# A change to a kernel

A Trainium2 kernel in raw Bass. Each change is traced through the code before it is run; then its result is given, and at the end why.

## The inputs

From the reference program:

~~~python
D_MODEL = 1024
BATCH = 1
SEQ = 128
DEPTH = 1
DEC_BATCH = 1
DEC_SEQ = 512
PAST_LEN = 128
GRID_W = 64
EPS = 1e-6
FOURIER_GROUPS = 8
FOURIER_GROUP_DIM = 128
FOURIER_DIM = FOURIER_GROUPS * FOURIER_GROUP_DIM
D_INNER = 2 * D_MODEL
HEAD_DIM = 64
N_HEADS = D_INNER // HEAD_DIM
N_GROUPS = 4
HEADS_PER_GROUP = N_HEADS // N_GROUPS
D_STATE = 128
GN = N_GROUPS * D_STATE
CONV_DIM = D_INNER + 2 * GN
CONV_W = 5
CHUNK = 128
COL_Z = FOURIER_DIM
COL_XBC = COL_Z + D_INNER
COL_DT = COL_XBC + CONV_DIM
COL_GATE = COL_DT + 2 * N_HEADS
D_IN_PROJ = COL_GATE + 2 * D_MODEL
PEER_HEADS = 8
N_KEYS = 128
N_EXPERTS = N_KEYS * N_KEYS
D_KEY = 256
HALF_KEY = D_KEY // 2
TOPK = 16
TOKEN_BLOCK = 128
kernel_name = 'hybrid_fnet_ssd_peer_diffusion_step'
_drawn_inputs = setup_inputs
def setup_inputs(seed: int = 0) -> dict:
    key = jax.random.key(seed)
    ks = jax.random.split(key, 32)
    f32 = jnp.float32
    nrm = lambda k, shape, s: jax.random.normal(k, shape, f32) * s
    dt0 = jnp.exp(jax.random.uniform(ks[14], (DEPTH, 2, N_HEADS), f32, np.log(1e-3), np.log(1e-1)))
    return {
        'x_prompt': nrm(ks[0], (BATCH, SEQ, D_MODEL), 1.0),
        'x_sample': nrm(ks[1], (DEC_BATCH, DEC_SEQ, D_MODEL), 1.0),
        'state_ssd': nrm(ks[2], (DEC_BATCH, DEPTH, 2, N_HEADS, HEAD_DIM, D_STATE), 0.1),
        'c': nrm(ks[3], (DEC_BATCH, D_MODEL), 1.0),
        'c_ctx': nrm(ks[4], (D_MODEL,), 1.0),
        'w_ada': nrm(ks[5], (DEPTH, D_MODEL, 6 * D_MODEL), 0.3 * D_MODEL ** -0.5),
        'b_ada': nrm(ks[6], (DEPTH, 6 * D_MODEL), 0.02),
        'norm_mix_pre': 1.0 + nrm(ks[7], (DEPTH, D_MODEL), 0.02),
        'norm_mix_post': 1.0 + nrm(ks[8], (DEPTH, D_MODEL), 0.02),
        'norm_ffn_pre': 1.0 + nrm(ks[9], (DEPTH, D_MODEL), 0.02),
        'norm_ffn_post': 1.0 + nrm(ks[10], (DEPTH, D_MODEL), 0.02),
        'w_in': nrm(ks[11], (DEPTH, D_MODEL, D_IN_PROJ), D_MODEL ** -0.5),
        'w_conv': nrm(ks[12], (DEPTH, CONV_W, CONV_DIM), CONV_W ** -0.5),
        'b_conv': nrm(ks[13], (DEPTH, CONV_DIM), 0.02),
        'a_log': jnp.log(jax.random.uniform(ks[15], (DEPTH, 2, N_HEADS), f32, 1.0, 16.0)),
        'dt_bias': dt0 + jnp.log(-jnp.expm1(-dt0)),
        'd_skip': 1.0 + nrm(ks[16], (DEPTH, 2, N_HEADS), 0.1),
        'ssd_norm': 1.0 + nrm(ks[17], (DEPTH, D_INNER), 0.02),
        'w_fourier': nrm(ks[18], (DEPTH, FOURIER_DIM, D_MODEL), FOURIER_DIM ** -0.5),
        'w_ssd_out': nrm(ks[19], (DEPTH, D_INNER, D_MODEL), D_INNER ** -0.5),
        'w_out': nrm(ks[20], (DEPTH, D_MODEL, D_MODEL), D_MODEL ** -0.5),
        'peer_query': nrm(ks[21], (DEPTH, D_MODEL, PEER_HEADS * D_KEY), D_MODEL ** -0.5),
        'peer_sub_keys': nrm(ks[22], (DEPTH, PEER_HEADS, 2, N_KEYS, HALF_KEY), HALF_KEY ** -0.5),
        'peer_u': nrm(ks[23], (DEPTH, N_EXPERTS, D_MODEL), D_MODEL ** -0.5),
        'peer_v': nrm(ks[24], (DEPTH, N_EXPERTS, D_MODEL), D_MODEL ** -0.5),
    }
def setup_inputs(seed=0):
    import zlib
    import numpy as np
    out = dict(_drawn_inputs(seed))
    spreads = {}
    factors = {'state_ssd': 3.555,
     'norm_mix_post': 4.766,
     'norm_ffn_post': 8.0,
     'd_skip': 2.868,
     'ssd_norm': 4.597}
    for name, (base, spread) in spreads.items():
        noise = np.random.default_rng([zlib.crc32(name.encode()), seed]).standard_normal(out[name].shape)
        drawn = base * np.exp(spread * noise) if base else spread * noise
        out[name] = __import__('jax').numpy.asarray(drawn.astype(out[name].dtype))
    for name, factor in factors.items():
        out[name] = (out[name] * factor).astype(out[name].dtype)
    return out
~~~

## The kernel

This version passes the check below. Parts that the changes do not touch are left out, as marked.

~~~python
from contextlib import ExitStack, contextmanager
import numpy as np
import concourse.bass as bass
from concourse import mybir
from concourse.bass import ds
F32 = mybir.dt.float32
BF16 = mybir.dt.bfloat16
U32 = mybir.dt.uint32
I32 = mybir.dt.int32
ACT = mybir.ActivationFunctionType
ALU = mybir.AluOpType
AX = mybir.AxisListType
P = 128
D = 1024
KT = D // P
# ... lines 16 to 21 left out
DI = HEADS * HD
# ... lines 23 to 27 left out
D_IN = COL_GATE + 2 * D
PH, TOPK, NKEY = 8, 16, 128
# ... lines 30 to 88 left out
def gates_before():
    at, done, s = {}, 0, 0
    places = [(name, i) for name in WITH if name[:2] != "WO" for i in range(4)]
    for name, i in places + [(name, i) for i in range(4) for name in ("WO0", "WO1")]:
        at[name, i] = []
        while done >= TOPK * (s + 1):
            at[name, i].append(s)
            s += 1
        done += WITH[name][i]
    return at, s, done
GATES, GATES_DONE, STEPS_DONE = gates_before()
PICKS = PH * TOPK
APART, WHOLE = (1, 2), (3, 4)
GATHERED = 3 * PICKS
U_SLOT = [k % 4 for k in range(PICKS + 32)] + [2 + k % 4 for k in range(PICKS + 32, GATHERED)]
V_SLOT = [k % 4 for k in range(GATHERED)]
def turns(slots):
    seen, number, before = {}, [], []
    for k, slot in enumerate(slots):
        before.append(seen.get(slot, (0, None))[1])
        seen[slot] = (seen.get(slot, (0, None))[0] + 1, k)
        number.append(seen[slot][0])
# ... lines 111 to 113 left out
APART_LEAD = 40
ASTEPS = 2 * PICKS + APART_LEAD
CTX_BESIDE = (5, 5, 5, 5, 4, 4, 0, 0)
APART_BESIDE = (0, 0, 0, 0, 0, 4, 8, 8)
APART_TOP_BESIDE = {3: 0, 5: 1, 7: 2}
APART_TOP_AT = {16 * n - 9: n for n in range(3, 2 * PH)}
APART_EARLY = 20
SOFTMAX_AT = 8
# ... lines 122 to 128 stand in the diff
NSLOT = 6
BLOCKS = ([("u", i) for i in FIRST_ORDER]
          + [blk for i in SECOND_ORDER for blk in (("v", i), ("u", HALF + i))]
          + [("v", HALF + i) for i in SECOND_ORDER])
B_SLOT = ([n % NSLOT for n in range(HALF)] + [n % NSLOT for n in range(2 * HALF)] + [n % NSLOT for n in range(HALF)])
B_TURN, B_BEFORE = turns(B_SLOT)
B_NUMBER = {blk: n for n, blk in enumerate(BLOCKS)}
U_ORDER = FIRST_ORDER + [HALF + i for i in SECOND_ORDER]
S_NUMBER = {i: n for n, i in enumerate(U_ORDER)}
def after_step(n):
# ... lines 139 to 146 stand in the diff
        step = after_step(n)
# ... lines 148 to 163 stand in the diff
BESIDE = {2: 3, 5: 4, 8: 5}
THIRDS = (0, 3, 6, KT)
COPY_AT = {u + 1: i for u, i in BESIDE.items()}
CONV_AT = {2: 2, 4: 3, 7: 4}
SILU_AT = {1: 0, 2: 1, 3: 2, 5: 3, 8: 4}
# ... lines 169 to 177 left out
class Chain:
    def __init__(self, eng, sem):
        self.eng, self.sem, self.n, self.marks = eng, sem, 0, 0
    def __call__(self, ins, wait=None):
        ins.then_inc(self.sem, 1)
        self.n, self.marks = self.n + 1, self.marks + 1
        if wait:
            wait(self.eng, self.sem, self.n)
        else:
            self.eng.wait_ge(self.sem, self.n)
    @contextmanager
    def loop(self, count, steps):
        start, before = self.n, self.marks
# ... lines 191 to 195 left out
def layer_kernel(nc, a, outs):
    y_out, st_out = outs
    with ExitStack() as ctx:
        def sb(name, shape, dt=F32):
            return ctx.enter_context(nc.sbuf_tensor(name, shape, dt))
        def sem(name):
            return ctx.enter_context(nc.semaphore(name))
        bank = [ctx.enter_context(nc.psum_tensor(f"bank{i}", [P, 512], F32)) for i in range(8)]
# ... lines 204 to 222 left out
        KB = 256
        arena = sb("arena", [P, 200 * KB])
        def at(kb, n):
            o = int(kb * KB)
            assert o + n <= 200 * KB, (kb, n)
            return arena[:, o:o + n]
# ... lines 229 to 235 left out
        x0 = at(92, NT * D).rearrange("p (t c) -> p t c", t=NT)
        pos0 = at(112, 4 * D).rearrange("p (t c) -> p t c", t=4)
        adar = at(52, 6 * D)
# ... lines 239 to 254 left out
        Us = [at(kb, NT * 512).rearrange("p (t c) -> p t c", t=NT) for kb in (92, 119.5)]
# ... lines 256 to 263 left out
        yTl = [at(kb, 4 * LAT).rearrange("p (k t) -> p k t", k=4) for kb in (158, 54, 64, 74)]
        a_c = at(186, D)
        a_l = at(142, 4 * D).rearrange("p (t c) -> p t c", t=4)
# ... lines 267 to 270 left out
        mix_c, x1_c, h2c = at(127.25, D), at(110, D), at(114, D)
        mix_l = at(68, 4 * D).rearrange("p (t c) -> p t c", t=4)
        x1_l = at(0, 4 * D).rearrange("p (t c) -> p t c", t=4)
        pos1 = at(142, 4 * D).rearrange("p (t c) -> p t c", t=4)
        rows = [[at(kb, D) for kb in two] for two in ((92, 84), (96, 88), (106, 158), (131.25, 162))]
        h2Tc = at(102, KT * P).rearrange("p (k t) -> p k t", k=KT)
        h2a = at(178, 2 * D).rearrange("p (t c) -> p t c", t=2)
        h2Tp = [at(kb, KT * 2 * P).rearrange("p (k t) -> p k t", k=KT) for kb in (52, 150)]
# ... lines 279 to 302 left out
        score_a = [at(kb, 2 * P) for kb in (*range(142, 150), *range(158, 162), 127.25, 128.25, 129.25, 130.25)]
        urow = [at(kb, D) for kb in (92, 96, 190, 194, 110, 114)]
        vrow = [at(kb, D) for kb in (166, 170, 174, 186)]
        pv_c, pv_a = at(135.25, D), [at(16, D), at(178, D)]
        tables_c = [at(125.75 + 0.5 * i, PICKS) for i in range(3)]
        tables_a = [at(kb, 2 * PICKS) for kb in (198, 199, 108)]
# ... lines 309 to 316 stand in the diff
            first = PICKS
            got = tables_c[which][:, n:n + count] if n < first else tables_a[which][:, n - first:n - first + count]
            return got.bitcast(I32) if which == 0 else got
        IDX, DTAB, WTAB = range(3)
        scratch = at(118, 6 * KB)
# ... lines 322 to 335 left out
        iota = shp[:, 6, :]
        S = {}
        def s(name):
            if name not in S:
                S[name] = sem(name)
            return S[name]
        NAMES = ("consts_in x_in pos_in w_free tm_full tm_free tr_full tr_free cond_ready ada_rows ada_done coef_ready "
                 "identb_ready x_ready ssq1 var1 std1 xn_ready wdt_in dt_full nega v_ready softp dA_ready cs_full "
                 "tmc_ready exps_ready tabs_ready ch_full ch_free conv_done silu_done cb_full cb_done h0_in "
                 "xd_ready st_full st_free cst_out eb_ready dAg_ready e_full e_done m_done yo_full y_full csb_ready csT_full csT_ready "
                 "y_free xD_ready d1_full d1_act d1_dve d2_act d2_full d2_free chm_in posm_in gt_used "
# ... lines 347 to 359 stand in the diff
        def wait_alone(eng, semaphore, value):
            eng.wait_ge(semaphore, value)
            if not isinstance(value, int):
                eng.sem_inc(s("waited"), 1)
        @block.sync
        def _(sp):
# ... lines 366 to 414 left out
            def slot_free(n):
# ... lines 416 to 421 left out
                elif name[0] == "Q":
                    sp.wait_ge(s("fq_full"), 8 * int(name[1]) + 8)
                elif who == "l" and name[:2] == "WO":
# ... lines 425 to 427 left out
            def load_tail(who, name):
# ... lines 429 to 431 left out
                src = {"Z": lambda: win[:, :, COL_Z + 512 * j:COL_Z + 512 * j + 512],
                       "FO": lambda: wf[:, :, wide],
                       "GA": lambda: win[:, :, COL_GATE + 512 * j:COL_GATE + 512 * j + 512],
                       "GB": lambda: win[:, :, COL_GATE + D + 512 * j:COL_GATE + D + 512 * j + 512],
# ... lines 436 to 469 left out
            def block_free(n):
                before = B_BEFORE[n]
                if before is None:
# ... lines 473 to 475 left out
                kind, i = BLOCKS[before]
                if kind == "u":
                    sp.wait_ge(s("s_full"), S_NUMBER[i] + 1)
                else:
                    sp.wait_ge(s("av_done"), i + 1)
            def load_block(n):
                kind, i = BLOCKS[n]
# ... lines 483 to 494 stand in the diff
        def _(pe):
            for nm in ("y_full",):
                pe.nop().then_inc(s(nm), 1)
            mm = nc.tensor.matmul
# ... lines 499 to 502 left out
            def ada_rows(n, slot, first=False):
# ... lines 504 to 507 left out
                for k in range(KT):
                    last = mm(bank[slot][0:2, :], cond[:, k, :], w[:, k, :], start=(k == 0), stop=(k == KT - 1))
# ... lines 510 to 520 left out
            def transpose_unit(u, blocks, bk=None):
                if not isinstance(u, int) or u >= 2:
                    pe.wait_ge(s("tr_free"), u - 1)
                b = bank[5 + (u % 2 if bk is None else bk)]
# ... lines 525 to 532 left out
            def xbc_tile(g, i, thirds=(0, 1, 2)):
# ... lines 534 to 542 left out
                for k in ks:
                    mm(bank[2][:, :], w[:, k, c0:c0 + P], hT[:, k, P:TOK], start=(k == 0), stop=(k == KT - 1),
# ... lines 545 to 547 left out
                for k in range(KT):
                    last = mm(bank[3][:, 0:P], w[:, k, c0:c0 + P], hT[:, k, 0:P],
# ... lines 550 to 557 left out
            for t in range(NT):
                for k in range(KT):
                    last = mm(bank[7][:, 64 * t:64 * t + 64], hT[:, k, t * P:(t + 1) * P], wdt[:, k, :],
# ... lines 561 to 565 left out
            for d in range(2):
                mm(b7[:, :, 32 * d:32 * d + 32], tri[d], dA[:, :, 32 * d:32 * d + 32], start=True, stop=True)
            mm(bank[0][:, 0:320], ones, dA.rearrange("p t h -> p (t h)"), start=True, stop=True).then_inc(s("cs_full"), 1)
            pe.wait_ge(s("identb_ready"), 1)
            def fourier_tile(q):
# ... lines 571 to 578 left out
                for k in range(KT):
                    last = mm(bank[2 + q % 2][:, :], hT[:, k, t * P:(t + 1) * P], w[:, k, :],
# ... lines 581 to 585 left out
            def scan_group(g, overlap):
# ... lines 587 to 598 left out
                for c in range(NT):
                    b = bank[4][:, c * P:(c + 1) * P] if c < 4 else bank[7][:, 0:P]
                    last = mm(b, BT[:, c * P:(c + 1) * P], CT[:, c * P:(c + 1) * P], start=True, stop=True)
                last.then_inc(s("cb_full"), 1)
                pe.wait_ge(s("tr_free"), g * XB_UNITS + T_XB + 7)
                for k, (d, c) in enumerate(STATES):
# ... lines 605 to 609 left out
                    mm(bank[k % 2][:, :], Btok[:, c, :], xd[:, k, :], start=True, stop=True).then_inc(s("st_full"), 1)
# ... lines 611 to 748 left out
            for j in range(4):
# ... lines 750 to 754 left out
                for i in range(4):
                    for k in range(KT):
                        last = mm(bank[j % 2][:, i * P:(i + 1) * P], w[:, k, i * P:(i + 1) * P], h2Tc[:, k, :],
# ... lines 758 to 760 left out
            for q4 in range(4):
                pe.wait_ge(s("ch_free"), 6 * NG + q4 + 1)
                for i in range(4):
                    hi = 4 * q4 + i
                    last = mm(bank[(2, 3, 4, 7)[q4]][:, i * P:(i + 1) * P], qTc[:, hi, :], keys[:, hi, :],
# ... lines 766 to 798 left out
            def out_of_tile(t):
                for j in range(2):
# ... lines 801 to 804 left out
                    for k in range(KT):
                        last = mm(bank[q % 5][:, :], rows_of(k), w[:, k, :], start=(k == 0), stop=(k == KT - 1))
# ... lines 807 to 818 left out
            def queries(half, pair):
# ... lines 820 to 826 left out
                for k in range(KT):
                    last = mm(bank[n % 4][:, 0:2 * P], w[:, k, c0:c0 + P], h2Tp[1 - pair][:, k, :],
                              start=(k == 0), stop=(k == KT - 1))
                last.then_inc(s("fq_full"), 1)
            def scores(h):
                for pair in range(2):
# ... lines 833 to 835 left out
                    for t in range(2):
                        for i in range(2):
                            last = mm(bank[4 + (2 * h + pair) % 4][:, (2 * t + i) * P:(2 * t + i + 1) * P],
# ... lines 839 to 856 left out
            def s_block(i):
                n, number = S_NUMBER[i], B_NUMBER["u", i]
                pe.wait_ge(b_in[B_SLOT[number]], 16 * B_TURN[number])
                if n >= 2:
                    pe.wait_ge(s("s_out"), n - 1)
                ut = blocks[B_SLOT[number]].rearrange("p (k j) -> p k j", k=KT)
                for k in range(KT):
                    last = mm(bank[4 + n % 2][:, 0:2 * P], ut[:, k, :], h2Tp[1][:, k, :], start=(k == 0), stop=(k == KT - 1))
                last.then_inc(s("s_full"), 1)
            def turn_tables():
                pe.wait_ge(s("gw_done"), 1)
                for w, table in enumerate((ij_w[0], ij_w[1], d_w)):
                    for t in range(2):
# ... lines 870 to 888 stand in the diff
                        last = mm(bank[2 * t + half][:, :], Aw[:, i % HALF, t * P:t * P + P], v[:, 512 * half:512 * half + 512],
                                  start=(i == 0), stop=(i == NKEY - 1), skip_group_check=True)
                last.then_inc(s("av_done"), 1)
            pe.wait_ge(s("fs_out"), 2 * PH)
            for n, i in enumerate(FIRST_ORDER):
                s_block(i)
                if n == 58:
# ... lines 896 to 909 stand in the diff
        def _(act):
            A = nc.scalar.activation
            ch = Chain(act, s("act"))
            act.wait_ge(s("consts_in"), 16 * len(CONSTS))
            A(cond[:], cond[:], ACT.Silu).then_inc(s("cond_ready"), 1)
            A(hrow[:, 0, :], hrow[:, 0, :], ACT.Exp).then_inc(s("nega"), 1)
            def take_ada(n):
                act.wait_ge(s("w_free"), n + 1)
                A(adar[0:2, 512 * n:512 * n + 512], bank[n % 2][0:2, :], ACT.Copy).then_inc(s("ada_rows"), 1)
# ... lines 919 to 921 left out
            for t in range(NT):
                act.wait_ge(s("x_ready"), t) if t else act.wait_ge(s("x_in"), 16 * NT)
                A(sq[:, t * D:(t + 1) * D], x0[:, t, :], ACT.Square, accum_out=stat[:, t:t + 1]).then_inc(s("ssq1"), 1)
# ... lines 925 to 938 left out
            def into_cin(g, i):
# ... lines 940 to 942 left out
                A(cin[:, i % 2, 2:130], bank[3][:, 0:P], ACT.Copy)
                A(cin[:, i % 2, 134:646], bank[2][:, :], ACT.Copy).then_inc(s("ch_free"), 1)
# ... lines 945 to 957 left out
            def take_fourier(q):
# ... lines 959 to 962 left out
                A(Us[j][:, t, :], bank[2 + q % 2][:, :], ACT.Copy).then_inc(s("tm_free"), 1)
            def scan_exps(g, overlap):
# ... lines 965 to 973 left out
                A(cbT[:, 0:4, :], bank[4][:, :].rearrange("p (t c) -> p t c", t=4), ACT.Copy)
                A(cbT[:, 4, :], bank[7][:, 0:P], ACT.Copy).then_inc(s("cb_done"), 1)
# ... lines 976 to 1010 left out
            def square(n, src, col, dst=None):
                if n >= 3:
                    act.wait_ge(s("sq_done"), n - 2)
                A(dump[n % 2] if dst is None else dst, src, ACT.Square, accum_out=stat[:, col:col + 1]).then_inc(s("sq_done"), 1)
# ... lines 1015 to 1020 left out
            def take_so(who, name):
                for i, t in enumerate(TILES[who]):
# ... lines 1023 to 1025 left out
                    take(Q[who, name] + i, gt[:, n % 4, 0:256], ACT.Copy, 256, scale=stat[:, 30 + t:31 + t])
# ... lines 1027 to 1041 left out
            def gates(item):
                act.wait_ge(s("u_used"), (item + 1) * TOPK)
                if item >= PH:
                    e, g_ = entries(DTAB, item * TOPK, TOPK), entries(WTAB, item * TOPK, TOPK)
                    A(e, e, ACT.Exp, accum_out=esum_a[:, item - PH:item - PH + 1])
                    A(g_, g_, ACT.Gelu_apprx_tanh).then_inc(s("ge_done"), 1)
                    return
                if item:
                    act.wait_ge(s("w_done"), item)
                A(ex, entries(DTAB, item * TOPK, TOPK), ACT.Exp, accum_out=esum)
                A(ge, dots[item % 2], ACT.Gelu_apprx_tanh).then_inc(s("ge_done"), 1)
# ... lines 1053 to 1058 left out
            def take_odd(f):
# ... lines 1060 to 1062 left out
                A(odds[f % 2], bank[f % 2][:, EVEN:LAT], ACT.Copy).then_inc(s("d2_act"), 1)
            for f in range(KT):
# ... lines 1065 to 1067 left out
                A(Pq[:, f % 2, 0:LAT], bank[5 + f % 2][:, :], ACT.Copy).then_inc(s("d1_act"), 1)
# ... lines 1069 to 1092 left out
            for i, t in enumerate(LAT4):
                take(Q["l", "FO0"] + i, a_out(t, slice(0, 512)), ACT.Copy)
            for j in range(4):
                act.wait_ge(s("ch_full"), 6 * NG + j + 1)
                A(qTc[:, 4 * j:4 * j + 4, :], bank[j % 2][:, :].rearrange("p (i t) -> p i t", i=4),
                  ACT.Copy).then_inc(s("ch_free"), 1)
            for u in range(4):
                act.wait_ge(s("sc_full"), u + 1)
                A(score_c[:, 512 * u:512 * u + 512], bank[(2, 3, 4, 7)[u]][:, :], ACT.Copy).then_inc(s("sc_free"), 1)
            for i, t in enumerate(LAT4):
                between("l", "FO1", i)
                take(Q["l", "FO1"] + i, a_out(t, slice(512, 1024)), ACT.Copy)
# ... lines 1105 to 1118 left out
            act.wait_ge(s("topk_done"), PH)
# ... lines 1120 to 1127 left out
            def take_h2(n):
                t = WO_ORDER[n]
                for h in range(2):
                    u = T_HL + 2 * n + h
                    act.wait_ge(s("tr_full"), u + 1)
                    A(h2Tp[t // 2 - (t % 2 == 0)][:, 4 * h:4 * h + 4, (t + 1) % 2 * P:((t + 1) % 2 + 1) * P],
                      bank[5 + u % 2][:, :].rearrange("p (k t) -> p k t", k=4), ACT.Copy).then_inc(s("tr_free"), 1)
# ... lines 1135 to 1148 left out
            def take_queries(half, pairs=(0, 1)):
                for pair in pairs:
# ... lines 1151 to 1154 left out
                    A(qTl[n % 8], bank[n % 4][:, 0:2 * P], ACT.Copy).then_inc(s("fq_out"), 1)
            def take_scores(h):
                act.wait_ge(s("fs_full"), 2 * h + 1)
                A(score_w[:, :, 256 * h:256 * h + 256], bank[4 + (2 * h) % 4][:, :].rearrange("p (t n) -> p t n", t=2),
                  ACT.Copy).then_inc(s("fs_out"), 1)
                act.wait_ge(s("fs_full"), 2 * h + 2)
                for t in range(2):
                    last = A(score_a[PH * t + h], bank[4 + (2 * h + 1) % 4][:, 256 * t:256 * t + 256], ACT.Copy)
                last.then_inc(s("fs_out"), 1)
            def tile_norm(n, src, out):
                ch(A(out, src, ACT.Square, accum_out=pstat[:, n, 0:1]))
                A(pstat[:, n, 1:2], pstat[:, n, 0:1], ACT.Sqrt, bias=eps[:], scale=1.0 / D).then_inc(s("pv_done"), 1)
# ... lines 1167 to 1176 left out
            for half in range(2, 2 * PH):
# ... lines 1178 to 1180 left out
                if half == 8:
                    for item in late:
                        gates(item)
            take_scores(PH - 1)
            def take_s(n, i):
                act.wait_ge(s("s_full"), n + 1)
                if i >= HALF:
                    act.wait_ge(s("av_done"), i - HALF + 1)
                elif i == 32:
                    act.wait_ge(s("topw_done"), 2 * PH)
                elif i == 48:
                    act.wait_ge(s("u_used"), PICKS + 30)
                A(Aw[:, i % HALF, :], bank[4 + n % 2][:, 0:2 * P], ACT.Gelu_apprx_tanh).then_inc(s("s_out"), 1)
            for n, i in enumerate(FIRST_ORDER):
                take_s(n, i)
                if n == 30:
                    act.wait_ge(s("vc_used"), PICKS)
                    tile_norm(0, pv_c, h2c)
# ... lines 1199 to 1201 left out
                for item in APART_GATES.get(("first", n), []):
                    gates(item)
                if n == 54:
                    store(0, 1)
            act.wait_ge(s("tw_full"), 1)
# ... lines 1207 to 1236 stand in the diff
            tile_norm(2, pv_a[1], scratch[:, 0:D])
            store(2, 3)
            act.wait_ge(s("av_done"), NKEY)
            for t in range(2):
                for half in range(2):
                    last = A(scratch[:, 512 * half:512 * half + 512], bank[2 * t + half][:, :], ACT.Square,
# ... lines 1243 to 1246 left out
            for t in range(2):
                act.wait_ge(s("pv_done"), 4 + t)
                A(pstat[:, 3 + t, 3:4], pstat[:, 3 + t, 1:2], ACT.Sqrt, bias=eps[:], scale=1.0 / D).then_inc(s("pv_done"), 1)
# ... lines 1250 to 1252 left out
        def _(pool):
            TT = nc.gpsimd.tensor_tensor
            with pool.Fori(0, NG) as g:
# ... lines 1256 to 1258 left out
                for k, (d, c) in enumerate(STATES):
                    if k < 4:
                        wait_alone(pool, s("tr_free"), g * XB_UNITS + T_XB + TURN.index(c) + 1)
                    TT(xd[:, k, :].rearrange("p (r w) -> p r w", r=HG), x8[c],
                       dtd[:, c, ds(g * HG + 32 * d, HG)].unsqueeze(2).broadcast_to([P, HG, HD]),
                       ALU.mult).then_inc(s("xd_ready"), 1)
                def decay_dt(u):
# ... lines 1266 to 1268 left out
                    TT(eb, eb, dt_[:, c, ds(g * HG + 32 + 4 * hq, 4)].unsqueeze(2).broadcast_to([P, 4, P]),
                       ALU.mult).then_inc(s("eb_ready"), 1)
                def x_skip(c):
                    wait_alone(pool, s("y_free"), g * NT + c + 1)
                    TT(xD.rearrange("p (r w) -> p r w", r=HG), x8[c],
                       dsum[:, ds(g * HG, HG)].unsqueeze(2).broadcast_to([P, HG, HD]),
                       ALU.mult).then_inc(s("xD_ready"), 1)
# ... lines 1276 to 1279 left out
            def u_row(k):
                if U_BEFORE[k] is not None:
# ... lines 1282 to 1285 left out
            def v_row(k):
                if V_BEFORE[k] is not None:
                    pool.wait_ge(s("vc_used"), V_BEFORE[k] + 1)
# ... lines 1289 to 1292 left out
            for j in range(CSTEPS):
                if j < PICKS:
                    if j % TOPK == 0:
                        pool.wait_ge(s("topk_done"), j // TOPK + 1)
# ... lines 1297 to 1301 left out
            asteps = iter(range(ASTEPS))
            def rows_of_apart(n):
                for _ in range(n):
                    j = next(asteps, None)
                    if j is None:
                        return
                    if j < 2 * PICKS:
                        if j % TOPK == 0:
                            pool.wait_ge(s("topk_done"), PH + j // TOPK + 1)
                        if j == 32:
                            pool.wait_ge(s("out_done"), 16)
# ... lines 1313 to 1326 stand in the diff
                dve.nop().then_inc(s(nm), 1)
            V = nc.vector
            TT, TS, STT, CP = V.tensor_tensor, V.tensor_scalar, V.scalar_tensor_tensor, V.tensor_copy
            ch = Chain(dve, s("dve"))
            def rstd(cols, n, std_sem, var_sem, turn=1):
                TS(cols, cols, 1.0 / n, EPS, ALU.mult, ALU.add).then_inc(s(var_sem), 1)
# ... lines 1333 to 1344 left out
            rstd(stat[:, 0:NT], D, "std1", "var1")
            ch(V.reciprocal(stat[:, 0:NT], stat[:, 0:NT]))
            dve.wait_ge(s("x_ready"), NT - 1)
            for t in range(NT):
                TS(x0[:, t, :], x0[:, t, :], stat[:, t:t + 1], None, ALU.mult).then_inc(s("xn_ready"), 1)
            dve.wait_ge(s("ada_done"), 1)
            ch(TT(mod[:], bank[7][:, 0:96].rearrange("p (m c) -> p m c", c=2),
                  adab[:].unsqueeze(2).broadcast_to([P, 48, 2]), ALU.add))
            for i, (m, n) in enumerate(((SC1, 0), (SC2, 2))):
                STT(scl[:, i], mod[:, m * 8:m * 8 + 8, :], 1.0, norms[:, n, :].unsqueeze(2).broadcast_to([P, KT, 2]),
                    ALU.add, ALU.mult)
            for i, (m, n) in enumerate(((GA1, 1), (GA2, 3))):
                last = TT(scl[:, 2 + i], mod[:, m * 8:m * 8 + 8, :], norms[:, n, :].unsqueeze(2).broadcast_to([P, KT, 2]),
                          ALU.mult)
            last.then_inc(s("coef_ready"), 1)
            dve.wait_ge(s("coef_ready"), 1)
            for t in range(NT):
                who = 1 if t else 0
                for h in range(2):
                    u = T_NORM1 + 2 * t + h
                    dve.wait_ge(s("tr_full"), u + 1)
                    for i in range(4):
                        k = 4 * h + i
                        last = TS(hT[:, k, t * P:(t + 1) * P], bank[5 + u % 2][:, i * P:(i + 1) * P],
                                  scl[:, 0, k, who:who + 1], mod[:, SH1 * 8 + k, who:who + 1], ALU.mult, ALU.add)
# ... lines 1370 to 1375 left out
            all5 = lambda r: r.unsqueeze(1).broadcast_to([P, NT, 64])
            ch(TT(v, b7, all5(hrow[:, 1, :]), ALU.add))
            STT(tmp, v, -1.0, v, ALU.mult, ALU.min).then_inc(s("v_ready"), 1)
            TS(dt_, v, 0.0, None, ALU.max)
            ch(TS(hrow[:, 0, :], hrow[:, 0, :], -1.0, None, ALU.mult))
            dve.wait_ge(s("softp"), 1)
            ch(TT(dt_, dt_, tmp, ALU.add))
            TT(dA, dt_, all5(hrow[:, 0, :]), ALU.mult).then_inc(s("dA_ready"), 1)
            dve.wait_ge(s("cs_full"), 1)
            ch(TS(ncs, b7, -1.0, None, ALU.mult))
# ... lines 1386 to 1395 left out
            TT(dtd, dt_, tmp, ALU.mult).then_inc(s("tabs_ready"), 1)
# ... lines 1397 to 1400 left out
            def convolve(g, i):
# ... lines 1402 to 1407 left out
                ch(TS(o, cin[:, i % 2, 0:644], w(0), convb[:, ds(tile, 1)], ALU.mult, ALU.add))
                for k in range(1, TAPS):
                    last = STT(o, cin[:, i % 2, k:k + 644], w(k), o, ALU.mult, ALU.add)
# ... lines 1411 to 1413 left out
            def scan_group(g, overlap):
# ... lines 1415 to 1426 left out
                per_head = lambda table, c, d: table[:, c, ds(g * HG + 32 * d, HG)].unsqueeze(2).broadcast_to([P, HG, HD])
                dve.wait_ge(s("h0_in"), g * 32 + 32)
                dve.wait_ge(s("tr_free"), g * XB_UNITS + T_XB + 7)
                for k, (d, c) in enumerate(STATES):
                    if c:
# ... lines 1432 to 1434 left out
                        ch(TT(r8(there), r8(here), per_head(ecd, c, d), ALU.mult))
# ... lines 1436 to 1456 left out
                for u in range(2 * NT):
# ... lines 1458 to 1465 left out
                    TT(Mm[:, u % 2], ef, cbT[:, c, :].unsqueeze(1).broadcast_to([P, 4, P]),
                       ALU.mult).then_inc(s("m_done"), 1)
# ... lines 1468 to 1481 left out
            def times_z(who, j):
                for i, t in enumerate(TILES[who]):
# ... lines 1484 to 1486 left out
                    TT(yy, yy, gt[:, n % 4, :], ALU.mult).then_inc(s("gt_used"), 1)
                    beside(who, f"Z{j}", i)
            def times_ga(who, j):
                for i, t in enumerate(TILES[who]):
# ... lines 1491 to 1493 left out
                    TT(ao, ao, gt[:, n % 4, :], ALU.mult).then_inc(s("gt_used"), 1)
# ... lines 1495 to 1516 left out
            def rstd(cols, n, turn):
                TS(cols, cols, 1.0 / n, EPS, ALU.mult, ALU.add).then_inc(s("var"), 1)
                dve.wait_ge(s("std"), turn)
                ch(V.reciprocal(cols, cols))
            def rstd_y(first, end, turn):
# ... lines 1522 to 1524 left out
                TS(cols, cols, 1.0 / DI, EPS, ALU.mult, ALU.add).then_inc(s("var"), 1)
# ... lines 1526 to 1546 left out
            def top(item):
# ... lines 1548 to 1578 left out
                else:
                    STT(entries(IDX, item * TOPK, TOPK), pick[:, 0:16], float(NKEY), pick[:, 16:32],
                        ALU.mult, ALU.add).then_inc(s("topk_done"), 1)
            def u_dot(k):
                item, m = divmod(k, TOPK)
# ... lines 1584 to 1586 left out
                V.tensor_tensor_reduce(out=urow[slot], in0=urow[slot], in1=h2c if item < PH else h2a[:, item // PH - 1, :],
                                       scale=1.0, scalar=0.0, op0=ALU.mult, op1=ALU.add, accum_out=to).then_inc(s("u_used"), 1)
            def weights(item):
                dve.wait_ge(s("ge_done"), item + 1)
                if item < PH:
                    ch(V.reciprocal(erec, esum))
                    STT(entries(WTAB, item * TOPK, TOPK), ge, erec, ex, ALU.mult, ALU.mult).then_inc(s("w_done"), 1)
# ... lines 1594 to 1597 left out
            def v_add(k):
# ... lines 1599 to 1601 left out
                if k % PICKS == 0:
                    TS(pv, vrow[slot], w, None, ALU.mult).then_inc(s("vc_used"), 1)
                else:
                    dve.wait_ge(s("vc_used"), k)
                    STT(pv, vrow[slot], w, pv, ALU.mult, ALU.add).then_inc(s("vc_used"), 1)
# ... lines 1607 to 1617 left out
            def context_steps(n):
                for _ in range(n):
                    j = next(steps, None)
                    if j is not None:
# ... lines 1622 to 1709 left out
            asteps = iter(range(ASTEPS))
            def apart_steps(n):
                for _ in range(n):
                    j = next(asteps, None)
                    if j is None:
                        return
                    if j < 2 * PICKS:
                        u_dot(PICKS + j)
                    if j >= APART_LEAD:
                        if j % TOPK == APART_LEAD % TOPK:
                            weights(PH + (j - APART_LEAD) // TOPK)
                        v_add(PICKS + j - APART_LEAD)
                    if j in APART_TOP_AT:
                        if APART_TOP_AT[j] == NORM_TOPS - PH:
                            dve.wait_ge(s("pv_done"), 2)
                        top(PH + APART_TOP_AT[j])
                    if j == RESULT_1_AT:
                        result(1, pv_a[0], row(3, 1), 2, 1)
            def result(t, pv, gain, done, n):
                dve.wait_ge(s("pv_done"), done)
                ch(V.reciprocal(pstat[:, n, 2:3], pstat[:, n, 1:2]))
                ch(STT(pv, pv, pstat[:, n, 2:3], gain, ALU.mult, ALU.mult))
                TT(x1(t), pv, x1(t), ALU.add).then_inc(s("out_ready"), 1)
            def weigh_whole():
                dve.wait_ge(s("ew_done"), 1)
                by_head = d_w.rearrange("p t (h k) -> p (t h) k", h=PH)
# ... lines 1736 to 1770 stand in the diff
                top(4 * PH + h)
                context_steps(CTX_BESIDE[h])
                if h in APART_TOP_BESIDE:
                    top(PH + APART_TOP_BESIDE[h])
                apart_steps(APART_BESIDE[h])
            result(0, pv_c, row(3, 0), 1, 0)
            apart_steps(SOFTMAX_AT)
# ... lines 1778 to 1786 stand in the diff
                dve.wait_ge(s("pv_done"), 3 + t)
                n = t
                ch(V.reciprocal(pstat[:, n, 2:3], pstat[:, n, 3:4]))
                for half in range(2):
                    part = slice(512 * half, 512 * half + 512)
                    ch(STT(pv_a[0][:, part], bank[2 * (t - 3) + half][:, :], pstat[:, n, 2:3], row(3, 1)[:, part],
                           ALU.mult, ALU.mult))
                TT(x1(t), pv_a[0], x1(t), ALU.add).then_inc(s("out_ready"), 1)
def shape_constants():
# ... lines 1796 to 1803 left out
    sel = np.where((i[:, None] < 96) & (i[:, None] % HEADS == np.arange(HEADS)[None, :]), -1.0, 0.0).astype(f)
    shp[:, 4] = np.where(i[:, None] <= i[None, :], 0, NEG)
    shp[:, 5] = np.where(i[:, None] >= i[None, :], 0, NEG)
# ... lines 1807 to 1810 left out
    quarter = D // 4
# ... lines 1812 to 1839 left out
def kernel(**inputs):
# ... lines 1841 to 1844 left out
    args = {k: nc.dram_tensor(f"in_{k}", v.shape, mybir.dt.from_np(v.dtype), kind="ExternalInput").ap()
            for k, v in arrays.items()}
    outs = (nc.dram_tensor("y_out", (TOK, D), F32, kind="ExternalOutput").ap(),
            nc.dram_tensor("state_out", (2, P, DI), F32, kind="ExternalOutput").ap())
# ... lines 1849 to 1851 left out
    return (y[0:P].reshape(1, P, D), y[P:].reshape(1, LAT, D),
            np.ascontiguousarray(st.transpose(0, 2, 1)).reshape(1, 1, 2, HEADS, HD, P))
~~~

## The check

Each version is built for the chip and then run in the instruction-level simulator with its race detector on. The run must end, and the outputs must be finite and agree with the reference within bounds. A version can fail by a data race, a semaphore race, a deadlock, NaN or inf, wrong values, a read of memory that it has not written, or a refusal by the build. The simulator fills memory that was never written with NaN and refuses most reads of bytes that still belong to an earlier tile. The race detector takes semaphore waits and drains, with what follows from them, as order. Queue order serves between TensorE's matmuls and transposes, except in the row-tile case below; on another engine it does not order a compute instruction's write after an earlier compute instruction's read, whatever the distance. It also counts as data races, when nothing orders them, two engines on one PSUM bank and 32-partition quadrant, reads included; two matmuls from different row tiles of one tiling mode into one bank and quadrant; and two Pool instructions in which different Q7 cores both read or both write the same 16 partitions, the cores being counted from each operand's start partition. A wait on an engine's compute instruction covers its earlier compute instructions. Most reads of SBUF or PSUM bytes last written under another tensor's name are refused, padding included.

## Change 1, to the kernel above

~~~diff
--- before.py
+++ after.py
@@ -122,7 +122,7 @@
 UNITS = 32
 UNIT = 8
 APART_BUILD = [int(u % 8 in (1, 4, 7)) for u in range(UNITS)]
-APART_BETWEEN = 112
+APART_BETWEEN = 104
 HALF = NKEY // 2
 FIRST_ORDER = list(range(0, 32)) + list(range(56, 64)) + list(range(32, 56))
 SECOND_ORDER = list(range(HALF))
@@ -139,8 +139,7 @@
     return 16 * n + 24
 START_1 = sum(APART_BESIDE) + APART_EARLY
 START_BETWEEN = START_1 + sum(APART_BUILD)
-START_2 = START_BETWEEN + APART_BETWEEN
-START_LAST = START_2 + sum(APART_BUILD)
+START_LAST = START_BETWEEN + APART_BETWEEN
 def gates_of_apart():
     at = {}
     for n in range(2 * PH):
@@ -148,16 +147,24 @@
         if step < START_1:
             where = ("first", 52 + 2 * n)
         elif step < START_BETWEEN:
-            where = ("build", 0, (step - START_1) * UNITS // sum(APART_BUILD))
-        elif step < START_2:
+            where = ("build", (step - START_1) * UNITS // sum(APART_BUILD))
+        elif step < START_LAST:
             where = ("between", (step - START_BETWEEN) * HALF // APART_BETWEEN)
-        elif step < START_LAST:
-            where = ("build", 1, (step - START_2) * UNITS // sum(APART_BUILD))
         else:
             where = ("last",)
         at.setdefault(where, []).append(PH + n)
     return at
 APART_GATES = gates_of_apart()
+GROUPS, IN_GROUP = 8, 2 * P // 8
+CHUNK = 4
+MULT_LAG = 20
+def mults_at():
+    at = {}
+    for n in range(HALF):
+        at.setdefault(START_BETWEEN + (MULT_LAG + n) * APART_BETWEEN // HALF, []).append(n)
+    return at
+MULTS_AT = mults_at()
+PAIRS = ((6, 7), (0, 1), (2, 3))
 NORM_STEP = max(PICKS + APART_LEAD, START_LAST)
 NORM_TOPS = PH + min(n for j, n in APART_TOP_AT.items() if j > NORM_STEP)
 RESULT_1_AT = NORM_STEP + 8
@@ -309,8 +316,11 @@
         ij_w = [at(kb, 2 * PICKS).rearrange("p (t n) -> p t n", t=2) for kb in (109, 139.25)]
         d_w = at(140.25, 2 * PICKS).rearrange("p (t n) -> p t n", t=2)
         turned_w = at(131.25, 3 * 2 * P).rearrange("p (w t) -> p w t", w=3)
-        hot_i = [at(134.25 + 2 * i, UNIT * HALF).rearrange("p (t i) -> p t i", t=UNIT) for i in range(2)]
+        hot_i = [at(kb, UNIT * P).rearrange("p (t i) -> p t i", t=UNIT) for kb in (134.25, 118)]
         hot_j = [at(36 + 4 * i, UNIT * P).rearrange("p (t j) -> p t j", t=UNIT) for i in range(2)]
+        staged = [at(20 + 8 * i, HALF * IN_GROUP).rearrange("p (i t) -> p i t", i=HALF) for i in range(2)]
+        gates_in = [at(131.25 + 4 * i, GROUPS * CHUNK * IN_GROUP).rearrange("p (g i t) -> p g i t", g=GROUPS, i=CHUNK)
+                    for i in range(2)]
         blocks = [at(20 + 4 * i, D) for i in range(NSLOT)]
         Aw = at(44, HALF * 2 * P).rearrange("p (i t) -> p i t", i=HALF)
         def entries(which, n, count=1):
@@ -347,13 +357,15 @@
                  "sq_done var std rstdy row_full row_free x1c_in x1_in pos1_in x1_done h2_ready "
                  "keys_in keys_l_in fq_full fq_out fs_full fs_out sc_full sc_free topk_done topw_done ge_done w_done u_used "
                  "vc_used pv_done out_ready out_done ew_done gw_done tw_full tw_out ieq_done ihot_done jhot_done "
-                 "g_full g_done s_full s_out av_done dve act waited")
+                 "g_full g_done gs_staged gs_out gm_done s_full s_out av_done dve act waited")
         for nm in NAMES.split():
             s(nm)
         w_in = [sem("w_slot0_in"), sem("w_slot1_in")]
         u_in = [sem(f"u_slot{i}_in") for i in range(6)]
         v_in = [sem(f"v_slot{i}_in") for i in range(4)]
+        gates_sem = [sem(f"gates_slot{i}_in") for i in range(2)]
         b_in = [sem(f"block_slot{i}_in") for i in range(NSLOT)]
+        gates_far = nc.dram_tensor("gates_far", (GROUPS, P, HALF * IN_GROUP), F32).ap()
         block = ctx.enter_context(nc.Block())
         win = a["w_in"].rearrange("(k p) n -> p k n", p=P)
         CONSTS = ["shp", "sel", "cond", "ada_b", "norms", "ssd_norm", "conv_w", "conv_b", "a_log", "dt_bias", "d_skip"]
@@ -483,12 +495,32 @@
                 block_free(n)
                 if HALF <= n < HALF + NSLOT and B_SLOT[n] >= 4:
                     sp.wait_ge(s("g_full"), UNITS)
-                if 3 * HALF <= n < 3 * HALF + NSLOT and B_SLOT[n] >= 4:
-                    sp.wait_ge(s("g_full"), 2 * UNITS)
                 src = a["peer_ut"][i] if kind == "u" else a["peer_v"][NKEY * i:NKEY * i + NKEY, :]
                 sp.dma_start(blocks[B_SLOT[n]], src).then_inc(b_in[B_SLOT[n]], 16)
-            for n in range(len(BLOCKS)):
+            far = gates_far.rearrange("g p (i t) -> p g i t", i=HALF)
+            def load_gates(c):
+                if c >= 2:
+                    sp.wait_ge(s("gm_done"), CHUNK * (c - 1))
+                sp.dma_start(gates_in[c % 2], far[:, :, CHUNK * c:CHUNK * c + CHUNK, :]).then_inc(gates_sem[c % 2], 16)
+            for n in range(HALF):
                 load_block(n)
+            for q in range(GROUPS):
+                sp.wait_ge(s("gs_staged"), 4 * q + 4)
+                sp.dma_start(gates_far[q], staged[q % 2].rearrange("p i t -> p (i t)")).then_inc(s("gs_out"), 16)
+            sp.wait_ge(s("gs_out"), 16 * GROUPS)
+            chunks = iter(range(HALF // CHUNK))
+            for n in range(HALF, len(BLOCKS)):
+                load_block(n)
+                passed = (n - HALF) // 2 if n < 3 * HALF else HALF + (n - 3 * HALF) // 2
+                if n == HALF + NSLOT:
+                    load_gates(next(chunks))
+                    load_gates(next(chunks))
+                if n % 2 and passed >= MULT_LAG + 7 and (passed - MULT_LAG - 7) % CHUNK == 0:
+                    c = next(chunks, None)
+                    if c is not None:
+                        load_gates(c)
+            for c in chunks:
+                load_gates(c)
             sp.wait_ge(s("out_done"), 16 * NT)
             sp.wait_ge(s("cst_out"), NG * 32 + 16)
         @block.tensor
@@ -870,19 +902,21 @@
                         last = nc.tensor.transpose(bank[6 + w // 2][:, (2 * w + t) % 4 * P:((2 * w + t) % 4 + 1) * P],
                                                    table[:, t, :], ident)
                 last.then_inc(s("tw_full"), 1)
-            def build_unit(g, u):
-                n = UNITS * g + u
-                pe.wait_ge(s("ihot_done"), n + 1)
-                pe.wait_ge(s("jhot_done"), n + 1)
-                if n >= 2:
-                    pe.wait_ge(s("g_done"), n - 1)
+            def build_unit(u):
+                pe.wait_ge(s("ihot_done"), u + 1)
+                pe.wait_ge(s("jhot_done"), u + 1)
+                if u >= 3:
+                    pe.wait_ge(s("g_done"), u - 2)
+                    pe.wait_ge(s("gs_staged"), u - 2)
                 for t in range(UNIT):
-                    last = mm(bank[6 + u % 2][:, HALF * t:HALF * t + HALF], hot_j[u % 2][:, t, :], hot_i[u % 2][:, t, :],
-                              start=True, stop=True)
+                    last = mm(bank[PAIRS[u % 3][t // 4]][:, P * (t % 4):P * (t % 4) + P], hot_j[u % 2][:, t, :],
+                              hot_i[u % 2][:, t, :], start=True, stop=True)
                 last.then_inc(s("g_full"), 1)
             def v_block(i):
                 number = B_NUMBER["v", i]
                 pe.wait_ge(b_in[B_SLOT[number]], 16 * B_TURN[number])
+                if i >= HALF:
+                    pe.wait_ge(s("gm_done"), i - HALF + 1)
                 v = blocks[B_SLOT[number]]
                 for t in range(2):
                     for half in range(2):
@@ -896,14 +930,12 @@
                     turn_tables()
             pe.wait_ge(s("tw_out"), 1)
             for u in range(UNITS):
-                build_unit(0, u)
+                build_unit(u)
             pe.wait_ge(s("g_done"), UNITS)
+            pe.wait_ge(s("gs_staged"), UNITS)
             for i in SECOND_ORDER:
                 v_block(i)
                 s_block(HALF + i)
-            for u in range(UNITS):
-                build_unit(1, u)
-            pe.wait_ge(s("g_done"), 2 * UNITS)
             for i in SECOND_ORDER:
                 v_block(HALF + i)
         @block.scalar
@@ -1207,30 +1239,30 @@
             A(turned_w[:, 0:2, :], bank[6][:, :].rearrange("p (w t) -> p w t", w=2), ACT.Copy)
             A(turned_w[:, 2, :], bank[7][:, 0:2 * P], ACT.Copy).then_inc(s("tw_out"), 1)
             act.wait_ge(s("tw_out"), 1)
-            def weigh_i(g, u):
-                act.wait_ge(s("ieq_done"), UNITS * g + u + 1)
-                for t in range(UNIT):
-                    one = hot_i[u % 2][:, t, :]
-                    last = A(one, one, ACT.Copy, scale=turned_w[:, 2, UNIT * u + t:UNIT * u + t + 1])
-                last.then_inc(s("ihot_done"), 1)
+            def take_gates(u):
+                act.wait_ge(s("g_full"), u + 1)
+                if u >= 8 and u % 4 == 0:
+                    act.wait_ge(s("gs_out"), 16 * (u // 4 - 1))
+                for q in range(2):
+                    t0 = (UNIT * u + 4 * q) % IN_GROUP
+                    last = A(staged[u // 4 % 2][:, :, t0:t0 + 4],
+                             bank[PAIRS[u % 3][q]][:, :].rearrange("p (t i) -> p i t", t=4)[:, HALF:, :], ACT.Copy)
+                last.then_inc(s("gs_staged"), 1)
             for u in range(UNITS):
-                weigh_i(0, u)
-                for item in APART_GATES.get(("build", 0, u), []):
+                take_gates(u)
+                for item in APART_GATES.get(("build", u), []):
                     gates(item)
             for n, i in enumerate(SECOND_ORDER):
                 take_s(HALF + n, HALF + i)
                 for item in APART_GATES.get(("between", n), []):
                     gates(item)
-            for u in range(UNITS):
-                weigh_i(1, u)
-                for item in APART_GATES.get(("build", 1, u), []):
-                    gates(item)
-            act.wait_ge(s("vc_used"), 2 * PICKS)
-            act.wait_ge(s("topk_done"), NORM_TOPS)
-            tile_norm(1, pv_a[0], scratch[:, 0:D])
             for n, item in enumerate(APART_GATES.get(("last",), [])):
                 gates(item)
-                if n == 1:
+                if n == 0:
+                    act.wait_ge(s("vc_used"), 2 * PICKS)
+                    act.wait_ge(s("topk_done"), NORM_TOPS)
+                    tile_norm(1, pv_a[0], scratch[:, 0:D])
+                if n == 2:
                     store(1, 2)
             act.wait_ge(s("vc_used"), 3 * PICKS)
             act.wait_ge(s("topk_done"), 3 * PH)
@@ -1313,14 +1345,28 @@
                         u_row(PICKS + j)
                     if j >= APART_LEAD:
                         v_row(PICKS + j - APART_LEAD)
-            def build(g):
-                for u in range(UNITS):
-                    rows_of_apart(APART_BUILD[u])
             rows_of_apart(START_1)
-            build(0)
-            rows_of_apart(APART_BETWEEN)
-            build(1)
-            rows_of_apart(ASTEPS)
+            pool.wait_ge(s("tw_out"), 1)
+            def weigh_i(u):
+                pool.wait_ge(s("ieq_done"), u + 1)
+                TT(hot_i[u % 2], hot_i[u % 2],
+                   turned_w[:, 2, UNIT * u:UNIT * u + UNIT].unsqueeze(2).broadcast_to([P, UNIT, P]),
+                   ALU.mult).then_inc(s("ihot_done"), 1)
+            def gate_block(n):
+                pool.wait_ge(s("s_out"), HALF + n + 1)
+                pool.wait_ge(gates_sem[n // CHUNK % 2], 16 * (n // CHUNK // 2 + 1))
+                part = Aw[:, n, :].rearrange("p (g t) -> p g t", g=GROUPS)
+                TT(part, part, gates_in[n // CHUNK % 2][:, :, n % CHUNK, :], ALU.mult).then_inc(s("gm_done"), 1)
+            weigh_i(0)
+            weigh_i(1)
+            for u in range(UNITS):
+                rows_of_apart(APART_BUILD[u])
+                if u + 2 < UNITS:
+                    weigh_i(u + 2)
+            for j in range(START_BETWEEN, ASTEPS):
+                rows_of_apart(1)
+                for n in MULTS_AT.get(j, []):
+                    gate_block(n)
         @block.vector
         def _(dve):
             for nm in ("y_free",):
@@ -1736,35 +1782,31 @@
                 ch(V.tensor_reduce(sums_w, by_head, AX.X, ALU.add))
                 ch(V.reciprocal(sums_w, sums_w))
                 TT(by_head, by_head, sums_w.unsqueeze(2).broadcast_to([P, 2 * PH, TOPK]), ALU.mult).then_inc(s("gw_done"), 1)
-            def equal_i(g, u):
-                n = UNITS * g + u
-                if n >= 2:
-                    dve.wait_ge(s("g_full"), n - 1)
-                TT(hot_i[u % 2], iota[:, HALF * g:HALF * g + HALF].unsqueeze(1).broadcast_to([P, UNIT, HALF]),
-                   turned_w[:, 0, UNIT * u:UNIT * u + UNIT].unsqueeze(2).broadcast_to([P, UNIT, HALF]),
-                   ALU.is_equal).then_inc(s("ieq_done"), 1)
-                if u < 2:
-                    dve.wait_ge(s("s_full"), HALF * (g + 1))
-                    if g:
-                        dve.wait_ge(s("av_done"), HALF * g)
-                TT(hot_j[u % 2], iota.unsqueeze(1).broadcast_to([P, UNIT, P]),
-                   turned_w[:, 1, UNIT * u:UNIT * u + UNIT].unsqueeze(2).broadcast_to([P, UNIT, P]),
-                   ALU.is_equal).then_inc(s("jhot_done"), 1)
-            def gate_unit(g, u):
-                n = UNITS * g + u
-                dve.wait_ge(s("g_full"), n + 1)
+            def equal(u):
+                if u >= 2:
+                    dve.wait_ge(s("g_full"), u - 1)
+                for w, hot, done in ((0, hot_i, "ieq_done"), (1, hot_j, "jhot_done")):
+                    if w and u < 2:
+                        dve.wait_ge(s("s_full"), HALF)
+                    TT(hot[u % 2], iota.unsqueeze(1).broadcast_to([P, UNIT, P]),
+                       turned_w[:, w, UNIT * u:UNIT * u + UNIT].unsqueeze(2).broadcast_to([P, UNIT, P]),
+                       ALU.is_equal).then_inc(s(done), 1)
+            def gate_unit(u):
+                dve.wait_ge(s("g_full"), u + 1)
                 if u == 0:
-                    dve.wait_ge(s("s_out"), HALF + HALF * g)
-                part = Aw[:, :, UNIT * u:UNIT * u + UNIT]
-                TT(part, part, bank[6 + u % 2][:, :].rearrange("p (t i) -> p i t", t=UNIT), ALU.mult).then_inc(s("g_done"), 1)
-            def build(g):
-                equal_i(g, 0)
-                equal_i(g, 1)
+                    dve.wait_ge(s("s_out"), HALF)
+                for q in range(2):
+                    part = Aw[:, :, UNIT * u + 4 * q:UNIT * u + 4 * q + 4]
+                    last = TT(part, part, bank[PAIRS[u % 3][q]][:, :].rearrange("p (t i) -> p i t", t=4)[:, 0:HALF, :], ALU.mult)
+                last.then_inc(s("g_done"), 1)
+            def build():
+                equal(0)
+                equal(1)
                 for u in range(UNITS):
                     apart_steps(APART_BUILD[u])
-                    gate_unit(g, u)
+                    gate_unit(u)
                     if u + 2 < UNITS:
-                        equal_i(g, u + 2)
+                        equal(u + 2)
             context_steps(4)
             for h in range(PH):
                 top(3 * PH + h)
@@ -1778,9 +1820,7 @@
             weigh_whole()
             apart_steps(APART_EARLY - SOFTMAX_AT)
             dve.wait_ge(s("tw_out"), 1)
-            build(0)
-            apart_steps(APART_BETWEEN)
-            build(1)
+            build()
             apart_steps(ASTEPS)
             result(2, pv_a[1], row(3, 1), 3, 2)
             for t in WHOLE:
~~~

### Trace

1. Diff, hunk by hunk:
   - Constants: `APART_BETWEEN` becomes 104 and there is one build. START_1 = 20 + 20 = 40, START_BETWEEN = 52, START_LAST = 156. `MULTS_AT` and `PAIRS` are new.
   - Arena: `hot_i` is now 4 KiB each at 134.25 and 118. `staged` is at 20 and 28, 8 KiB each. `gates_in` is at 131.25 and 135.25, 4 KiB each.
   - Names: semaphores `gs_staged`, `gs_out`, `gm_done`, `gates_sem[2]`; DRAM tensor `gates_far`.
   - SP: 8 stores of `staged`, then chunk loads among the block loads.
   - PE: `build_unit(u)` over banks 6/7, 0/1, 2/3. `v_block` for i >= 64 waits `gm_done`.
   - ACT: `take_gates` replaces `weigh_i`, and the norm moves into the "last" gates.
   - Pool: `weigh_i` and `gate_block`.
   - DVE: `equal`, `gate_unit` and a single `build`.

2. Constants and gates. `after_step` shows `return 16 * n + 24`. By that line, items n=0..8 have steps 24..152 and n=9 has 168, so "last" holds items 17..23. Is any item late? `weights(8+k)` runs at j = 40+16k, and the gate of item k needs `u_used` only up to j = 16k+15. That leaves slack on both sides.

3. Arena. `staged` 20..36 covers blocks 0..3. Its first write is `take_gates(0)`, after `g_full` 1, and PE issues that matmul after all 64 `s_block` calls. Reloads of those blocks come after `sp.wait_ge(s("gs_out"), 16 * GROUPS)`. `gates_in` 131.25..139.25 covers `turned_w` and `hot_i[0]`. Its first load follows that same wait, which implies all 32 units were multiplied, and so also weighed on Pool. Both are closed.

4. `hot_i[1]` 118..122 lies in `scratch`, which the later tops use. Does a top meet the build? Tops fall at j=39 and j=55, and the build covers steps 40..51. The one at 55 follows `gate_unit(31)`, which waits `g_full` 32. For the one at 39, whether its last reads lie in these bytes depends on lines left out. No finding rests on it.

5. `hot_i` handoff. `equal(u)` for u >= 2 waits `g_full` u-1, so PE has read unit u-2. Pool waits `ieq_done` u+1 and multiplies in SBUF, with a broadcast of `turned_w` guarded by `tw_out`. PE waits `ihot_done` and `jhot_done`. Both Pool operands use all 128 partitions, which is legal. `hot_j` at 36..44 covers blocks 4 and 5; its first writes wait `s_full` 64.

6. PSUM writes. Unit u writes 4 x 128 columns in each of two banks, each matmul with start=True on disjoint columns, so nothing accumulates. Unit 0 uses banks 6,7; unit 1 uses 0,1; unit 2 uses 2,3; unit 3 uses 6,7 again. Before unit 3, PE waits `g_done` 1 and `gs_staged` 1, so both readers of unit 0 are finished. Before `v_block(0)` it waits 32 on each. PE against the readers is closed.

7. PSUM readers against each other: what orders ACT and DVE on one bank? For unit 0, DVE `gate_unit(0)` does `dve.wait_ge(s("g_full"), u + 1)`, i.e. 1, and `s_out` 64, then reads `bank[PAIRS[0][0]]` = bank 6, columns i 0..63 of each token, then bank 7. ACT `take_gates(0)` does `act.wait_ge(s("g_full"), u + 1)`, also 1, then reads bank 6, columns i 64..127, then bank 7. Both cover all 128 partitions, hence all four quadrants. `s_out` 64 is raised by ACT's earlier `take_s` instructions, so it does not put `take_gates(0)` before the DVE read. ACT never waits `g_done`, and DVE never waits `gs_staged`.

8. Is there an indirect order? Unit 10 uses PAIRS[1], banks 0,1. PE waited `g_done` 8 and `gs_staged` 8, ordering both readers of unit 7 before it, but not the two readers of unit 10. Unit 31, on the same banks, is alike. The gates that ACT runs inside the build wait `u_used`, which relates to DVE dots and not to `gate_unit` of the same unit. At u=0 and q=0 nothing lies between: both engines are released by the same `g_full` increment. The Trainium skill's PSUM page says any two of the engines on one bank and quadrant collide, read with read and disjoint columns included, and that colliding reads return wrong data. The check counts the pair as a data race. The finding stands.

9. `gs_out`. The stores of groups 0 and 1 both raise it. ACT at u=8 waits `gs_out` 16 before overwriting `staged[0]`. Store 1 is issued after `gs_staged` 8, so both can be in flight. The skill's DMA page warns that on a shared semaphore the later DMA's engine completions can fill the earlier one's count. This is a second suspicion, of class C, and comes at unit 8, later than unit 0.

10. Deadlock. Chunk c >= 2 is requested at passed = 19+4c and waits `gm_done` 4(c-1), whose last block sits at Pool step 52 + (15+4c)*1.625. For c=2 that is gate_block(3), step 89. DVE weights by then reach item 11, whose gate is after between index 12, and ACT can be at about 27. For c=12, requested at n=199, `gm_done` 44 needs Pool step 154, with gates up to index 51. For m >= 6, loading block 192+m needs `av_done` 64+m-5, thus chunk (m-6)//4; chunk 12 is needed only at m=54 and is loaded after m=7. The norm waits `vc_used` 256 (j=167) and `topk_done` 20 (j=167); DVE needs `pv_done` 2 only at j=176. No cycle.

11. Second-half multiply. `gate_block(n)` waits `s_out` 65+n and `gates_sem[n//4%2]` 16*(n//8+1), and each slot's sem has one load in flight, because of `gm_done`. `v_block(64+n)` waits `gm_done` n+1. The DRAM layout g,p,(i,t) matches on both sides, and `gs_out` 128 precedes every read.

12. Ranking. The ACT/DVE collision on banks 6 and 7 at unit 0 is unordered on every schedule and recurs in all 32 units; the shared `gs_out` wait comes later. The expected result is a data race reported on a PSUM bank during the first build unit.

Verdict before the run: it fails with a data race (chance of passing: 4 in 100).

### Result

The version failed with a data race.

~~~text
PsumBankConflict: PSUM bank conflict (core 0): DVE READ(bank6) and the earlier Activation READ(bank6) both use PSUM bank 6, partitions 0-31, and nothing orders them: the earlier instruction is Activation instruction #763 and engine DVE is only synchronized with Activation instructions through #762.
Prior Instruction I-8026 : ACT Activation wait:S[g_full]>=1 out=[dt.float32@arena_set+5120:[[51200, 128], [32, 64], [1, 4]]] in=[dt.float32@bank6_set+64:[[512, 128], [1, 64], [128, 4]], 0, 1, 0] func=ActivationFunctionType.Copy 
Current Instruction I-15734 : DVE TensorTensor wait:S[s_out]>=64 out=[dt.float32@arena_set+11264:[[51200, 128], [256, 64], [1, 4]]] in=[dt.float32@arena_set+11264:[[51200, 128], [256, 64], [1, 4]], dt.float32@bank6_set:[[512, 128], [1, 64], [128, 4]]] op=AluOpType.mult 
~~~

## Trying a fix

Step 7 found this fault: Activation instruction #763 is `take_gates(0)` on bank 6, and the DVE `TensorTensor` of `gate_unit(0)` is ordered only through #762. The repair orders the two readers; the `gs_out` overlap of step 9 is mended too.

~~~diff
--- before.py
+++ after.py
@@ -507,4 +507,6 @@
             for q in range(GROUPS):
                 sp.wait_ge(s("gs_staged"), 4 * q + 4)
+                if q:
+                    sp.wait_ge(s("gs_out"), 16 * q)
                 sp.dma_start(gates_far[q], staged[q % 2].rearrange("p i t -> p (i t)")).then_inc(s("gs_out"), 16)
             sp.wait_ge(s("gs_out"), 16 * GROUPS)
@@ -1794,4 +1796,5 @@
             def gate_unit(u):
                 dve.wait_ge(s("g_full"), u + 1)
+                dve.wait_ge(s("gs_staged"), u + 1)
                 if u == 0:
                     dve.wait_ge(s("s_out"), HALF)
~~~

`gs_staged` u+1 comes after both ACT reads of unit u, so DVE follows ACT on each bank; PE's `g_done` wait already orders ACT's next read there. ACT needs nothing from `gate_unit(u)` to stage unit u, so no cycle is seen. Each later store's increments now follow those counted before it. The remaining risk is a fault later in the run, in the chunk loads, the Pool multiplies or the moved norm, that the first stop hid. Chance of passing: 77 in 100.

The patched version passed the check.

The run confirms that the two readers are now ordered and that no later fault stops the run; the version was not run on a chip. The patch cures the collision. It orders more than the rule asks: DVE waits for both ACT reads of a unit before its own first, where one count per bank would do. The stores now go one at a time, where one semaphore per slot would do. That hunk was not tested alone.

## Why change 1 failed

The rule that decides the case is per PSUM bank and quadrant, reads included, so disjoint columns do not help; it stands in the check and on the PSUM page of the Trainium skill. In the kernel before the change, `gate_unit` was the only reader of these banks in a build: ACT's `weigh_i` touched SBUF alone.

A chip would be harmed as well where the reads overlap: the same page measured ScalarE-read with VectorE-read in one bank and quadrant as raising `PSUM_COLLISION`, with wrong data in the readers.

The trace in hindsight. The forecast was right. Step 7 decided it, and step 8 rightly rules out an indirect order through PE's waits. Step 4 left the top at j=39 open because its lines are left out, and nothing rested on it.

The failing run stopped before the `gs_out` wait of step 9 was tested. By the rule for counted waits the doubt was sound: store 1 was ordered neither after ACT's wait at u=8 nor after the increments of store 0. In the patched version store q is issued after `gs_out` has reached `16 * q`, so its increments follow the counted ones. The passing run shows no deadlock from the gate schedule of step 10, which the patch leaves as it was.

To carry over. When a change gives a PSUM bank a second reading engine, look for waits that order one reader's access after the other's, directly or through a third engine: a common wait on the matmul and disjoint columns do not keep them apart within one bank and quadrant.
